# A change to a kernel

A Trainium2 kernel in Tile. Each change is traced through the code before it is run; then its result is given, and at the end why.

## The inputs

From the reference program:

~~~python
D_MODEL = 1024
BATCH = 1
SEQ = 1024
DEPTH = 2
RET_HEADS = 4
RET_HEAD_DIM = 128
RET_CHUNK = 128
DSA_HEADS = 8
DSA_HEAD_DIM = 64
DSA_PATTERNS = ((128, 1), (512, 4), (2048, 16))
DSA_BLOCK = 128
T5_BUCKETS = 32
T5_MAX_DIST = 2048
MLSTM_HEADS = 4
MLSTM_HEAD_DIM = 256
MLSTM_CHUNK = 128
MLSTM_CONV = 4
D_FF = 2816
FFN_CONV = 3
LN_EPS = 1e-5
DEEPNORM_ALPHA = (2.0 * DEPTH) ** 0.25
DEEPNORM_BETA = (8.0 * DEPTH) ** -0.25
N_EVEN = (DEPTH + 1) // 2
N_ODD = DEPTH // 2
RET_W = RET_HEADS * RET_HEAD_DIM
DSA_W = DSA_HEADS * DSA_HEAD_DIM
MIX_W_EVEN = RET_W + DSA_W
EVEN_IN = 4 * RET_W + 3 * DSA_W
EVEN_SPLITS = (RET_W, 2 * RET_W, 3 * RET_W, 4 * RET_W, 4 * RET_W + DSA_W, 4 * RET_W + 2 * DSA_W)
MLSTM_W = MLSTM_HEADS * MLSTM_HEAD_DIM
ODD_IN = 4 * MLSTM_W + 2 * MLSTM_HEADS
ODD_SPLITS = (2 * MLSTM_W, 3 * MLSTM_W, 4 * MLSTM_W)
kernel_name = "hybrid_retention_dilated_mlstm_deepnorm"
_drawn_inputs = setup_inputs
def setup_inputs(seed: int = 0) -> dict:
    key = jax.random.key(seed)
    ks = jax.random.split(key, 16)
    f32 = jnp.float32
    def nrm(k, shape, scale):
        return jax.random.normal(k, shape, f32) * scale
    d_in = D_MODEL ** -0.5
    x = nrm(ks[0], (BATCH, SEQ, D_MODEL), 1.0)
    even_scale = np.ones(EVEN_IN, np.float32)
    even_scale[2 * RET_W:3 * RET_W] = DEEPNORM_BETA
    even_scale[4 * RET_W + 2 * DSA_W:] = DEEPNORM_BETA
    even_w_in = nrm(ks[1], (N_EVEN, D_MODEL, EVEN_IN), d_in) * jnp.asarray(even_scale)
    even_w_out = nrm(ks[2], (N_EVEN, MIX_W_EVEN, D_MODEL), MIX_W_EVEN ** -0.5 * DEEPNORM_BETA)
    rel_bias = nrm(ks[3], (T5_BUCKETS, DSA_HEADS), 0.5)
    odd_scale = np.ones(ODD_IN, np.float32)
    odd_scale[2 * MLSTM_W:3 * MLSTM_W] = DEEPNORM_BETA
    odd_w_in = nrm(ks[4], (N_ODD, D_MODEL, ODD_IN), d_in) * jnp.asarray(odd_scale)
    i_bias = nrm(ks[5], (N_ODD, MLSTM_HEADS), 0.1)
    f_bias = jnp.linspace(3.0, 6.0, MLSTM_HEADS, dtype=f32) + nrm(ks[6], (N_ODD, MLSTM_HEADS), 0.1)
    odd_gate_b = jnp.concatenate([i_bias, f_bias], axis=-1)
    odd_conv_w = nrm(ks[7], (N_ODD, MLSTM_CONV, 2 * MLSTM_W), MLSTM_CONV ** -0.5)
    odd_w_out = nrm(ks[8], (N_ODD, MLSTM_W, D_MODEL), MLSTM_W ** -0.5 * DEEPNORM_BETA)
    ffn_w_up = nrm(ks[9], (DEPTH, D_MODEL, 2 * D_FF), d_in * DEEPNORM_BETA)
    ffn_conv_w = nrm(ks[10], (DEPTH, FFN_CONV, D_FF), FFN_CONV ** -0.5)
    ffn_conv_b = nrm(ks[11], (DEPTH, D_FF), 0.02)
    ffn_w_down = nrm(ks[12], (DEPTH, D_FF, D_MODEL), D_FF ** -0.5 * DEEPNORM_BETA)
    ln_g = 1.0 + nrm(ks[13], (DEPTH, 2, D_MODEL), 0.02)
    ln_b = nrm(ks[14], (DEPTH, 2, D_MODEL), 0.02)
    return {"x": x, "even_w_in": even_w_in, "even_w_out": even_w_out, "rel_bias": rel_bias, "odd_w_in": odd_w_in, "odd_gate_b": odd_gate_b, "odd_conv_w": odd_conv_w, "odd_w_out": odd_w_out, "ffn_w_up": ffn_w_up, "ffn_conv_w": ffn_conv_w, "ffn_conv_b": ffn_conv_b, "ffn_w_down": ffn_w_down, "ln_g": ln_g, "ln_b": ln_b}
def setup_inputs(seed=0):
    import zlib
    import numpy as np
    out = dict(_drawn_inputs(seed))
    spreads = {}
    factors = {'rel_bias': 7.818, 'odd_conv_w': 42.984, 'ffn_conv_b': 8.0, 'odd_w_out': 2.743}
    for name, (base, spread) in spreads.items():
        noise = np.random.default_rng([zlib.crc32(name.encode()), seed]).standard_normal(out[name].shape)
        drawn = base * np.exp(spread * noise) if base else spread * noise
        out[name] = __import__('jax').numpy.asarray(drawn.astype(out[name].dtype))
    for name, factor in factors.items():
        out[name] = (out[name] * factor).astype(out[name].dtype)
    return out
~~~

## The kernel

This version passes the check below. Parts that the changes do not touch are left out, as marked.

~~~python
import math
from contextlib import ExitStack
import numpy as np
import concourse.bass as bass
import concourse.tile as tile
from concourse import mybir
from concourse.masks import make_identity
F32 = mybir.dt.float32
F32R = mybir.dt.float32r
AF = mybir.ActivationFunctionType
ALU = mybir.AluOpType
PSUM = bass.MemoryType.PSUM
DRAM = bass.MemoryType.DRAM
P = 128
S = 1024
D = 1024
NT = S // P
KT = D // P
HALF = 512
DEPTH = 2
RET_HEADS = 4
DSA_HEADS = 8
ML_HEADS = 4
ML_DIM = 256
D_FF = 2816
NF = D_FF // P
EPS = 1e-5
ALPHA = (2.0 * DEPTH) ** 0.25
BIG = 1.0e30
VLEN = S + P - 1
GROUP = 3
LAG = 2
def shape_tables():
# ... lines 34 to 43 left out
    scale = f32(d) ** f32(-0.5)
# ... lines 45 to 49 left out
    cd = [float(x) for x in np.exp(lg * f32(P))]
    maskt = np.where(rel >= 0, 0.0, -BIG).astype(f32)
    sel = np.zeros((P, ML_HEADS * P), f32)
    for h in range(ML_HEADS):
        sel[h, h * P:(h + 1) * P] = 1.0
    ret = np.concatenate([ctab, stab, dec, qw, kw], 1).astype(f32)
    odd = np.concatenate([maskt, sel, -sel], 1).astype(f32)
    delta = S - 1 - np.arange(VLEN)
    n = np.maximum(delta, 0)
    large = 16 + (np.log(np.maximum(n, 1).astype(f32) / f32(16)) / f32(math.log(2048 / 16)) * f32(16)).astype(np.int32)
    bucket = np.where(n < 16, n, np.minimum(large, 31))
    times = ((delta >= 0) & (delta <= 128)).astype(int)
# ... lines 62 to 71 left out
class Trunk:
    def __init__(self, tc, ctx, cd):
        self.tc, self.nc, self.ctx, self.cd = tc, tc.nc, ctx, cd
        pool = lambda name, **kw: ctx.enter_context(tc.tile_pool(name=name, **kw))
        self.const = pool("const", bufs=1)
        self.opp = pool("opp", bufs=1)
        self.rawp = pool("rawp", bufs=3)
        self.wp = pool("wp", bufs=3)
        self.xp = pool("xp", bufs=8)
        self.small = pool("small", bufs=6)
        self.pj = pool("pj", bufs=2, space=PSUM)
        self.sm = pool("sm", bufs=4, space=PSUM)
        self.dram = pool("dram", bufs=1, space=DRAM)
        nc = self.nc
        self.ident = self.const.tile([P, P], F32, name="ident")
        make_identity(nc, self.ident)
        self.half = self.const.tile([P, 1], F32, name="half")
        nc.gpsimd.memset(self.half, -0.5)
        self.op_hi = self.opp.tile([P, KT, S], F32R, name="op_hi")
        self.op_lo = self.opp.tile([P, KT, S], F32R, name="op_lo")
    def pst(self, name="sm"):
        return self.sm.tile([P, HALF], F32, name=name, tag="sm")
    def split(self, raw, shape, tag, pool=None):
        nc, pool = self.nc, pool or self.wp
        hi = pool.tile(shape, F32R, name=f"{tag}h", tag=f"{tag}h")
        lo = pool.tile(shape, F32R, name=f"{tag}l", tag=f"{tag}l")
        nc.scalar.copy(out=hi, in_=raw)
        nc.vector.tensor_sub(out=lo, in0=raw, in1=hi)
        return hi, lo
    def cols(self, w, c0):
        raw = self.rawp.tile([P, KT, P], F32, name="raw", tag="raw")
        self.nc.sync.dma_start(out=raw, in_=w[:, c0:c0 + P].rearrange("(k p) c -> p k c", p=P))
        return self.split(raw, [P, KT, P], "w")
    def project(self, hl, name="pj"):
        nc = self.nc
        hi, lo = hl
        ps = self.pj.tile([P, S], F32, name=name, tag="pj")
        for h in range(2):
            c = slice(h * HALF, (h + 1) * HALF)
            for k in range(KT):
                nc.tensor.matmul(ps[:, c], lhsT=hi[:, k, :], rhs=self.op_hi[:, k, c], start=k == 0, stop=False)
                nc.tensor.matmul(ps[:, c], lhsT=hi[:, k, :], rhs=self.op_lo[:, k, c], start=False, stop=False)
                nc.tensor.matmul(ps[:, c], lhsT=lo[:, k, :], rhs=self.op_hi[:, k, c], start=False, stop=k == KT - 1)
        return ps
    def to_operand(self, xt, t):
        nc = self.nc
        c = slice(t * P, (t + 1) * P)
        for g in range(2):
            ps = self.pst("xT")
            for j in range(4):
                k = 4 * g + j
                nc.tensor.transpose(out=ps[:, j * P:(j + 1) * P], in_=xt[:, k * P:(k + 1) * P], identity=self.ident)
            v = ps.rearrange("p (j c) -> p j c", c=P)
            nc.scalar.copy(out=self.op_hi[:, 4 * g:4 * g + 4, c], in_=v)
            nc.vector.tensor_sub(out=self.op_lo[:, 4 * g:4 * g + 4, c], in0=v, in1=self.op_hi[:, 4 * g:4 * g + 4, c])
    def row_table(self, src, n, name):
        nc = self.nc
        rows = self.const.tile([P, P], F32, name=f"{name}_rows")
        for r0, ap in src:
            nc.sync.dma_start(out=rows[r0:r0 + ap.shape[0], :], in_=ap)
        ps = self.pst("rows")
        nc.tensor.transpose(out=ps[:, 0:n], in_=rows[0:n, :], identity=self.ident[0:n, 0:n])
        out = self.const.tile([P, n], F32, name=name)
        nc.vector.tensor_copy(out=out, in_=ps[:, 0:n])
        return out
    def rstd(self, var, n):
        nc = self.nc
        ve = self.small.tile([P, n], F32, name="ve", tag=f"ve{n}")
        nc.vector.tensor_scalar_add(out=ve, in0=var, scalar1=EPS)
        r = self.small.tile([P, n], F32, name="rs", tag=f"rs{n}")
        nc.gpsimd.tensor_tensor(out=r, in0=ve, in1=self.half.to_broadcast([P, n]), op=ALU.pow)
        return r
    def norm_tile(self, x, gb):
        nc = self.nc
        st = self.small.tile([P, 12], F32, name="st", tag="st")
        for h in range(2):
            nc.vector.bn_stats(out=st[:, 6 * h:6 * h + 6], in_=x[:, h * HALF:(h + 1) * HALF])
        mv = self.small.tile([P, 2], F32, name="mv", tag="mv")
        nc.vector.bn_aggr(out=mv, in_=st)
        r = self.rstd(mv[:, 1:2], 1)
        nm = self.small.tile([P, 1], F32, name="nm", tag="nm")
        nc.vector.tensor_scalar(out=nm, in0=mv[:, 0:1], scalar1=r, scalar2=-1.0, op0=ALU.mult, op1=ALU.mult)
        nc.scalar.activation(out=x, in_=x, func=AF.Identity, scale=r, bias=nm)
        nc.vector.tensor_mul(out=x, in0=x, in1=gb[0])
        nc.vector.tensor_add(out=x, in0=x, in1=gb[1])
    def load_gb(self, pool, tag, g, b):
        out = []
        for ap in (g, b):
            t = pool.tile([P, D], F32, name="gb", tag=tag)
            self.nc.sync.dma_start(out=t, in_=ap.partition_broadcast(P))
            out.append(t)
        return out
    def mixer_out(self, y, w_out, x_dram, gb_of, x_after):
        nc, tc = self.nc, self.tc
        with tc.tile_pool(name="outw", bufs=4) as dp, tc.tile_pool(name="outg", bufs=2) as gp:
            gb = self.load_gb(gp, "gb", *gb_of)
            for h in range(2):
                c = slice(h * HALF, (h + 1) * HALF)
                for k in range(KT):
                    nc.scalar.copy(out=self.op_hi[:, k, c], in_=y[k][:, c])
                    nc.vector.tensor_sub(out=self.op_lo[:, k, c], in0=y[k][:, c], in1=self.op_hi[:, k, c])
            xs = [None] * NT
            for dh in range(2):
                dc = slice(dh * HALF, (dh + 1) * HALF)
                w = []
                for kk in range(KT // 2):
                    raw = self.rawp.tile([P, 2, HALF], F32, name="raw", tag="raw")
                    nc.sync.dma_start(out=raw, in_=w_out[2 * kk * P:(2 * kk + 2) * P, dc].rearrange("(k p) c -> p k c", p=P))
                    w.append(self.split(raw, [P, 2, HALF], "d", dp))
                for t in range(NT):
                    tt = slice(t * P, (t + 1) * P)
                    if dh == 0:
                        xs[t] = self.xp.tile([P, D], F32, name="xs", tag="xs")
                        nc.sync.dma_start(out=xs[t], in_=x_dram[tt, :])
                    ps = self.pst("mix")
                    for k in range(KT):
                        hi, lo = w[k // 2]
                        hi, lo = hi[:, k % 2, :], lo[:, k % 2, :]
                        nc.tensor.matmul(ps, lhsT=self.op_hi[:, k, tt], rhs=hi, start=k == 0, stop=False)
                        nc.tensor.matmul(ps, lhsT=self.op_hi[:, k, tt], rhs=lo, start=False, stop=False)
                        nc.tensor.matmul(ps, lhsT=self.op_lo[:, k, tt], rhs=hi, start=False, stop=k == KT - 1)
                    nc.vector.scalar_tensor_tensor(out=xs[t][:, dc], in0=xs[t][:, dc], scalar=ALPHA, in1=ps, op0=ALU.mult, op1=ALU.add)
                    if dh == 1:
                        self.norm_tile(xs[t], gb)
                        if t >= LAG:
                            self.to_operand(xs[t - LAG], t - LAG)
            for t in range(NT - LAG, NT):
                self.to_operand(xs[t], t)
        return xs
    def ffn(self, layer, xs, w_up, conv_w, conv_b, w_down, gb_of, out):
        nc, tc = self.nc, self.tc
        with tc.tile_pool(name="act", bufs=4) as ap, tc.tile_pool(name="down", bufs=GROUP) as dp, \
                tc.tile_pool(name="tmp", bufs=3) as tp:
            par = self.row_table(
                [(0, conv_w.rearrange("k (f p) -> (k f) p", p=P)), (3 * NF, conv_b.rearrange("(f p) -> f p", p=P))],
                4 * NF, f"ffn{layer}")
            col = lambda k, f: par[:, k * NF + f:k * NF + f + 1]
            for g0 in range(0, NF, GROUP):
                fs = list(range(g0, min(g0 + GROUP, NF)))
                acts, downs = [], []
                for f in fs:
                    gate = self.project(self.cols(w_up, f * P), "gate")
                    t = tp.tile([P, S], F32, name="t", tag="t")
                    nc.scalar.activation(out=t, in_=gate, func=AF.Identity, scale=col(2, f), bias=col(3, f))
                    for s in (1, 2):
                        nc.vector.scalar_tensor_tensor(out=t[:, s:], in0=gate[:, :S - s], scalar=col(2 - s, f), in1=t[:, s:], op0=ALU.mult, op1=ALU.add)
                    nc.scalar.activation(out=t, in_=t, func=AF.Silu)
                    up = self.project(self.cols(w_up, D_FF + f * P), "up")
                    nc.vector.tensor_mul(out=t, in0=up, in1=t)
                    acts.append(self.split(t, [P, S], "a", ap))
                for f in fs:
                    raw = self.rawp.tile([P, D], F32, name="raw", tag="raw")
                    nc.sync.dma_start(out=raw, in_=w_down[f * P:(f + 1) * P, :])
                    downs.append(self.split(raw, [P, D], "d", dp))
                last = fs[-1] == NF - 1
                if last:
                    gb = self.load_gb(tp, "t", *gb_of)
                for t in range(NT):
                    tt = slice(t * P, (t + 1) * P)
                    for dh in range(2):
                        dc = slice(dh * HALF, (dh + 1) * HALF)
                        ps = self.pst("dn")
                        for j in range(len(fs)):
                            (ah, al), (wh, wl) = acts[j], downs[j]
                            nc.tensor.matmul(ps, lhsT=ah[:, tt], rhs=wh[:, dc], start=j == 0, stop=False)
                            nc.tensor.matmul(ps, lhsT=ah[:, tt], rhs=wl[:, dc], start=False, stop=False)
                            nc.tensor.matmul(ps, lhsT=al[:, tt], rhs=wh[:, dc], start=False, stop=j == len(fs) - 1)
                        if g0 == 0:
                            nc.vector.scalar_tensor_tensor(out=xs[t][:, dc], in0=xs[t][:, dc], scalar=ALPHA, in1=ps, op0=ALU.mult, op1=ALU.add)
                        else:
                            nc.vector.tensor_add(out=xs[t][:, dc], in0=xs[t][:, dc], in1=ps)
                    if last:
                        self.norm_tile(xs[t], gb)
                        nc.sync.dma_start(out=out[tt, :], in_=xs[t])
                        if layer + 1 < DEPTH and t >= LAG:
                            self.to_operand(xs[t - LAG], t - LAG)
                if last and layer + 1 < DEPTH:
                    for t in range(NT - LAG, NT):
                        self.to_operand(xs[t], t)
    def even_mixer(self, w_in, rel_bias, t_onehot, t_nlog, t_ret):
        nc, tc = self.nc, self.tc
        y = [None] * KT
        vd = self.dram.tile([DSA_HEADS, VLEN], F32, name="vd")
        with tc.tile_pool(name="u", bufs=8) as up:
            with tc.tile_pool(name="bias0", bufs=1) as bp:
                rb = bp.tile([32, DSA_HEADS], F32, name="rb")
                oh = bp.tile([32, VLEN], F32, name="oh")
                nl = bp.tile([DSA_HEADS, VLEN], F32, name="nl")
                nc.scalar.dma_start(out=rb, in_=rel_bias)
                nc.scalar.dma_start(out=oh, in_=t_onehot)
                nc.scalar.dma_start(out=nl, in_=t_nlog)
                for c0 in range(0, VLEN, HALF):
                    n = min(HALF, VLEN - c0)
                    ps = self.pst("bias")
                    nc.tensor.matmul(ps[0:DSA_HEADS, 0:n], lhsT=rb, rhs=oh[:, c0:c0 + n], start=True, stop=True)
                    nc.vector.scalar_tensor_tensor(out=nl[:, c0:c0 + n], in0=ps[0:DSA_HEADS, 0:n], scalar=-1.0, in1=nl[:, c0:c0 + n], op0=ALU.mult, op1=ALU.add)
                nc.scalar.dma_start(out=vd, in_=nl)
            with tc.tile_pool(name="dsa", bufs=1) as dp:
                for pair in range(DSA_HEADS // 2):
                    y[4 + pair] = self.dsa_pair(pair, w_in, up, dp, vd)
            with tc.tile_pool(name="ret", bufs=1) as rp:
                tab = rp.tile([P, 2 * S + 2 * RET_HEADS * P + RET_HEADS], F32, name="rtab")
                nc.sync.dma_start(out=tab, in_=t_ret)
                for h in range(RET_HEADS):
                    y[h] = self.ret_head(h, w_in, up, rp, tab)
        return y
    def to_tokens(self, src, dst_of):
        nc = self.nc
        for t0 in range(0, NT, 4):
            ps = self.pst("tok")
            for j in range(4):
                nc.tensor.transpose(out=ps[:, j * P:(j + 1) * P], in_=src[:, (t0 + j) * P:(t0 + j + 1) * P], identity=self.ident)
            nc.vector.tensor_copy(out=dst_of(t0), in_=ps.rearrange("p (j c) -> p j c", c=P))
    def dsa_pair(self, pair, w_in, up, dp, vd):
# ... lines 286 to 288 left out
        ps = self.project(self.cols(w_in, base + pair * P), "qd")
        qT = up.tile([P, S], F32, name="qT", tag="u")
        c3 = lambda a: a.rearrange("p (n c) -> p n c", c=P)
        nc.scalar.mul(out=c3(qT), in_=c3(ps)[:, :, ::-1], mul=-0.125)
        ps = self.project(self.cols(w_in, base + w + pair * P), "kd")
        kT = up.tile([P, S], F32, name="kT", tag="u")
        nc.vector.tensor_copy(out=kT, in_=ps)
        ps = self.project(self.cols(w_in, base + 2 * w + pair * P), "vd")
        vT = up.tile([P, S], F32, name="vT", tag="u")
        nc.scalar.copy(out=vT, in_=ps)
        v = up.tile([P, NT, P], F32, name="v", tag="u")
        self.to_tokens(vT, lambda t0: v[:, t0:t0 + 4, :])
        y = self.xp.tile([P, S], F32, name="yd", tag="xs")
        bias = []
        for hh in range(2):
            bt = dp.tile([P, S], F32, name="bias", tag="bias", bufs=2)
# ... lines 305 to 308 left out
        probs, pts = {}, {}
        def logits(i):
            n = P * (i + 1)
            ps = [self.pj.tile([P, S], F32, name="s", tag="pj") for _ in heads]
# ... lines 313 to 316 left out
            for hh in range(2):
                p = dp.tile([P, S], F32, name="p", tag="p", bufs=3)
                mn = self.small.tile([P, 1], F32, name="mn", tag="mn")
# ... lines 320 to 322 left out
                den = self.small.tile([P, 1], F32, name="den", tag="den")
                nc.scalar.activation(out=p[:, 0:n], in_=p[:, 0:n], func=AF.Exp, scale=-1.0, bias=mn, accum_out=den)
                rd = self.small.tile([P, 1], F32, name="rd", tag="rd")
# ... lines 326 to 328 left out
        def transposed(i):
            for hh in range(2):
                p = probs[i, hh]
                pt = pts[i, hh] = dp.tile([P, NT, P], F32, name="pt", tag="pt", bufs=4)
                for j0 in range(0, i + 1, 4):
                    nj = min(4, i + 1 - j0)
                    ps = self.pst("pT")
                    for j in range(j0, j0 + nj):
                        nc.tensor.transpose(out=ps[:, (j - j0) * P:(j - j0 + 1) * P], in_=p[:, j * P:(j + 1) * P], identity=self.ident)
                    eng = nc.scalar.copy if (hh + j0 // 4) % 2 else nc.vector.tensor_copy
                    eng(out=pt[:, j0:j0 + nj, :], in_=ps[:, 0:nj * P].rearrange("p (j c) -> p j c", c=P))
        def values(i):
            if i % 4 == 0:
                pts["o"] = self.pst("o")
            ps = pts["o"][:, (i % 4) * P:(i % 4 + 1) * P]
            for j in range(i + 1):
                for hh, hp in enumerate(heads):
                    nc.tensor.matmul(ps[hp, :], lhsT=v[:, j, hp], rhs=pts[i, hh][:, j, :], start=j == 0, stop=j == i)
            if i % 4 == 3:
                nc.scalar.copy(out=c3(y[:, (i - 3) * P:(i + 1) * P]), in_=c3(pts["o"])[:, :, ::-1])
# ... lines 349 to 356 left out
    def ret_head(self, h, w_in, up, rp, tab):
# ... lines 358 to 363 left out
        def rotated(c0, name):
            ps = self.project(self.cols(w_in, c0 + h * P), name)
            out = up.tile([P, S], F32, name=f"{name}T", tag="u")
            sw = up.tile([P, S], F32, name="sw", tag="u")
            nc.vector.tensor_mul(out=out, in0=ps, in1=ctab)
            nc.scalar.copy(out=sw[0:64, :], in_=ps[64:P, :])
            nc.scalar.copy(out=sw[64:P, :], in_=ps[0:64, :])
            nc.vector.tensor_mul(out=sw, in0=sw, in1=stab)
            nc.vector.tensor_add(out=out, in0=out, in1=sw)
            return out
        kT = rotated(w, "k")
        ps = self.project(self.cols(w_in, 2 * w + h * P), "vr")
        vT = up.tile([P, S], F32, name="vT", tag="u")
        nc.scalar.copy(out=vT, in_=ps)
        v = up.tile([P, NT, P], F32, name="v", tag="u")
        self.to_tokens(vT, lambda t0: v[:, t0:t0 + 4, :])
        qT = rotated(0, "q")
        qTw = up.tile([P, S], F32, name="qTw", tag="u")
        c3 = lambda a: a.rearrange("p (n c) -> p n c", c=P)
        nc.vector.tensor_mul(out=c3(qTw), in0=c3(qT), in1=qw.unsqueeze(1).to_broadcast([P, NT, P]))
        ps = self.project(self.cols(w_in, 3 * w + h * P), "g")
        gate = up.tile([P, S], F32, name="gate", tag="u")
        nc.scalar.activation(out=gate, in_=ps, func=AF.Silu)
        y = self.xp.tile([P, S], F32, name="yr", tag="xs")
        r_prev = None
        for b in range(2):
            bc = slice(b * HALF, (b + 1) * HALF)
            kt = rp.tile([P, 4, P], F32, name="kt", tag="kt", bufs=2)
# ... lines 392 to 400 left out
            sT = rp.tile([P, 4, P], F32, name="sT", tag="sT", bufs=2)
# ... lines 402 to 407 left out
            for j in range(4):
# ... lines 409 to 414 left out
                if n < NT - 1:
                    r = rp.tile([P, P], F32, name="r", tag="r", bufs=3)
# ... lines 417 to 421 left out
            st = self.small.tile([P, 4, 6], F32, name="str", tag="str")
            mv = self.small.tile([P, 4, 2], F32, name="mvr", tag="mvr")
# ... lines 424 to 427 left out
            yn = rp.tile([P, 4, P], F32, name="yn", tag="yn", bufs=2)
# ... lines 429 to 435 left out
    def odd_gates(self, w_in, gate_b, t_odd, up, gp):
        nc = self.nc
        H = ML_HEADS
        g0 = 4 * ML_HEADS * ML_DIM
        tab = gp.tile([P, (1 + 2 * H) * P], F32, name="otab")
        nc.sync.dma_start(out=tab, in_=t_odd)
        raw = self.rawp.tile([P, KT, P], F32, name="raw", tag="raw")
        nc.gpsimd.memset(raw, 0.0)
        for r0, c0 in ((0, g0), (32, g0 + H)):
            nc.sync.dma_start(out=raw[:, :, r0:r0 + H], in_=w_in[:, c0:c0 + H].rearrange("(k p) c -> p k c", p=P))
        gbias = gp.tile([P, 1], F32, name="gbias")
        nc.sync.dma_start(out=gbias[0:H, :], in_=gate_b[0:H].unsqueeze(1))
        nc.sync.dma_start(out=gbias[32:32 + H, :], in_=gate_b[H:2 * H].unsqueeze(1))
        ps = self.project(self.split(raw, [P, KT, P], "w"), "gates")
        lo, mid = slice(0, H), slice(32, 32 + H)
        row = lambda n: up.tile([P, S], F32, name=n, tag="u")
        li, f, e = row("li"), row("f"), row("e")
# ... lines 453 to 463 left out
        G = row("G")
# ... lines 465 to 468 left out
        mx = gp.tile([P, S], F32, name="mx")
        nc.vector.tensor_tensor_scan(out=mx[lo], data0=m[lo], data1=G[lo], initial=0.0, op0=ALU.add, op1=ALU.max)
        mp = gp.tile([H, NT], F32, name="mp")
# ... lines 472 to 476 left out
        last = gp.tile([H, NT], F32, name="last")
# ... lines 478 to 484 left out
        gt = gp.tile([P, NT, 4, H], F32, name="gt")
# ... lines 486 to 490 left out
        aold = gp.tile([P, H, NT], F32, name="aold")
        ps = self.pst("aold")
        for h in range(H):
            nc.tensor.matmul(ps[:, h * NT:(h + 1) * NT], lhsT=tab[0:H, (1 + h) * P:(2 + h) * P], rhs=last, start=True, stop=True)
        nc.vector.tensor_copy(out=aold, in_=ps[:, 0:H * NT].rearrange("p (h n) -> p h n", h=H))
        return tab, mx, gt, aold
    def conv_silu(self, ps, out, par, f, n, taps):
        nc = self.nc
        col = lambda k: par[:, k * n + f:k * n + f + 1]
        nc.scalar.activation(out=out, in_=ps, func=AF.Copy, scale=col(taps - 1))
        for s in range(1, taps):
            nc.vector.scalar_tensor_tensor(out=out[:, s:], in0=ps[:, :S - s], scalar=col(taps - 1 - s), in1=out[:, s:], op0=ALU.mult, op1=ALU.add)
        nc.scalar.activation(out=out, in_=out, func=AF.Silu)
    def odd_mixer(self, w_in, gate_b, conv_w, t_odd):
        nc, tc = self.nc, self.tc
        y = []
        par = self.row_table([(0, conv_w.rearrange("k (f p) -> (k f) p", p=P))], 64, "oddconv")
        with tc.tile_pool(name="ou", bufs=9) as up, tc.tile_pool(name="og", bufs=1) as gp:
            gates = self.odd_gates(w_in, gate_b, t_odd, up, gp)
            for h in range(ML_HEADS):
                y += self.ml_head(h, w_in, par, gates, up, gp)
        return y
    def ml_head(self, h, w_in, par, gates, up, gp):
        nc = self.nc
        tab, mx, gt, aold = gates
        H, W = ML_HEADS, ML_HEADS * ML_DIM
        c3 = lambda a: a.rearrange("p (n c) -> p n c", c=P)
        qk = []
        for part in range(2):
            for d in range(2):
                f = part * 8 + 2 * h + d
                ps = self.project(self.cols(w_in, f * P), "qk")
                t = up.tile([P, S], F32, name="qk", tag="u")
# ... lines 524 to 526 left out
        v = gp.tile([P, NT, ML_DIM + 1], F32, name="v", tag="v")
        nc.gpsimd.memset(v[:, :, ML_DIM:], 1.0)
        for d in range(2):
            ps = self.project(self.cols(w_in, 2 * W + (2 * h + d) * P), "vm")
            vT = up.tile([P, S], F32, name="vT", tag="u")
            nc.scalar.copy(out=vT, in_=ps)
            self.to_tokens(vT, lambda t0: v[:, t0:t0 + 4, d * P:(d + 1) * P])
        og, y = [], []
        for d in range(2):
            ps = self.project(self.cols(w_in, 3 * W + (2 * h + d) * P), "om")
            o = up.tile([P, S], F32, name="og", tag="u")
            nc.scalar.activation(out=o, in_=ps, func=AF.Sigmoid)
            og.append(o)
            y.append(self.xp.tile([P, S], F32, name="ym", tag="xs"))
        state = None
        for b in range(2):
            bc = slice(b * HALF, (b + 1) * HALF)
            ps = self.pst("mxb")
            nc.tensor.matmul(ps, lhsT=tab[0:H, (1 + H + h) * P:(2 + H + h) * P], rhs=mx[0:H, bc], start=True, stop=True)
            E = gp.tile([P, 4, P], F32, name="E", tag="E", bufs=2)
# ... lines 547 to 555 left out
            yb = gp.tile([P, 4, ML_DIM], F32, name="yb", tag="yb")
            for j in range(4):
                n = 4 * b + j
                c = slice(n * P, (n + 1) * P)
                num = gp.tile([P, ML_DIM + 1], F32, name="num", tag="num", bufs=2)
# ... lines 561 to 571 left out
                den = self.small.tile([P, 1], F32, name="dm", tag="dm")
# ... lines 573 to 575 left out
                rd = self.small.tile([P, 1], F32, name="rm", tag="rm")
                nc.vector.reciprocal(out=rd, in_=den)
                nc.vector.tensor_scalar_mul(out=yb[:, j, :], in0=num[:, 0:ML_DIM], scalar1=rd)
                if n < NT - 1:
# ... lines 580 to 582 left out
                    kt = gp.tile([P, ML_DIM], F32, name="ktm", tag="ktm", bufs=2)
                    nc.scalar.activation(out=kt, in_=ps[:, 0:ML_DIM], func=AF.Copy, scale=gt[:, n, 2, h:h + 1])
                    new = gp.tile([P, 2, ML_DIM + 1], F32, name="state", tag="state", bufs=2)
# ... lines 586 to 599 left out
def build(tc, a, cd, stages=("even", "ffn0", "odd", "ffn1")):
    nc = tc.nc
    with ExitStack() as ctx:
        m = Trunk(tc, ctx, cd)
        x0 = a["x"][0]
        out = a["out"][0]
        x2 = m.dram.tile([S, D], F32, name="x2")
        for t in range(NT):
            xt = m.xp.tile([P, D], F32, name="x0", tag="xs")
            nc.sync.dma_start(out=xt, in_=x0[t * P:(t + 1) * P, :])
            m.to_operand(xt, t)
        ln = lambda l, i: (a["ln_g"][l, i], a["ln_b"][l, i])
        y = m.even_mixer(a["even_w_in"][0], a["rel_bias"], a["t_onehot"], a["t_nlog"], a["t_ret"])
        xs = m.mixer_out(y, a["even_w_out"][0], x0, ln(0, 0), None)
        m.ffn(0, xs, a["ffn_w_up"][0], a["ffn_conv_w"][0], a["ffn_conv_b"][0], a["ffn_w_down"][0], ln(0, 1), x2)
        y = m.odd_mixer(a["odd_w_in"][0], a["odd_gate_b"][0], a["odd_conv_w"][0], a["t_odd"])
        xs = m.mixer_out(y, a["odd_w_out"][0], x2, ln(1, 0), None)
        m.ffn(1, xs, a["ffn_w_up"][1], a["ffn_conv_w"][1], a["ffn_conv_b"][1], a["ffn_w_down"][1], ln(1, 1), out)
_INS = ["x", "even_w_in", "even_w_out", "rel_bias", "odd_w_in", "odd_gate_b", "odd_conv_w", "odd_w_out",
        "ffn_w_up", "ffn_conv_w", "ffn_conv_b", "ffn_w_down", "ln_g", "ln_b"]
def kernel(**inputs):
    import concourse.bacc as bacc
    from concourse.bass_utils import run_bass_kernel_spmd
    tables, cd = shape_tables()
    nc = bacc.Bacc("TRN2", target_bir_lowering=False, num_devices=1)
    arrays, aps = {}, {}
    for name, arr in [(n, inputs[n]) for n in _INS] + list(tables.items()):
        arr = np.ascontiguousarray(arr)
        arrays[f"in_{name}"] = arr
        aps[name] = nc.dram_tensor(f"in_{name}", arr.shape, mybir.dt.from_np(arr.dtype), kind="ExternalInput").ap()
    aps["out"] = nc.dram_tensor("out_0", (1, S, D), F32, kind="ExternalOutput").ap()
    with tile.TileContext(nc) as tc:
        build(tc, aps, cd)
    r = run_bass_kernel_spmd(nc, [arrays], core_ids=[0])
    return r.results[0]["out_0"]
~~~

## The check

Each version is built for the chip and then run in the instruction-level simulator with its race detector on. The run must end, and the outputs must be finite and agree with the reference within bounds. A version can fail by a data race, a semaphore race, a deadlock, NaN or inf, wrong values, a read of memory that it has not written, or a refusal by the build. The simulator fills memory that was never written with NaN and refuses most reads of bytes that still belong to an earlier tile. Tile gives a tile its slot at its first write; tiles of one tag take their slots in the order in which the code first writes them, while other ready work may be reordered; a deadlock over slots is found when the kernel is built. The race detector takes semaphore waits and drains, with what follows from them, as order. Queue order serves between TensorE's matmuls and transposes, except in the row-tile case below; on another engine it does not order a compute instruction's write after an earlier compute instruction's read, whatever the distance. It also counts as data races, when nothing orders them, two engines on one PSUM bank and 32-partition quadrant, reads included; two matmuls from different row tiles of one tiling mode into one bank and quadrant; and two Pool instructions in which different Q7 cores both read or both write the same 16 partitions, the cores being counted from each operand's start partition. A wait on an engine's compute instruction covers its earlier compute instructions. Most reads of SBUF or PSUM bytes last written under another tensor's name are refused, padding included.

## Change 1, to the kernel above

~~~diff
--- before.py
+++ after.py
@@ -1,5 +1,5 @@
 import math
-from contextlib import ExitStack
+from contextlib import ExitStack, contextmanager
 import numpy as np
 import concourse.bass as bass
 import concourse.tile as tile
@@ -53,7 +53,7 @@
     for h in range(ML_HEADS):
         sel[h, h * P:(h + 1) * P] = 1.0
     ret = np.concatenate([ctab, stab, dec, qw, kw], 1).astype(f32)
-    odd = np.concatenate([maskt, sel, -sel], 1).astype(f32)
+    odd = np.concatenate([maskt, sel], 1).astype(f32)
     delta = S - 1 - np.arange(VLEN)
     n = np.maximum(delta, 0)
     large = 16 + (np.log(np.maximum(n, 1).astype(f32) / f32(16)) / f32(math.log(2048 / 16)) * f32(16)).astype(np.int32)
@@ -75,12 +75,10 @@
         pool = lambda name, **kw: ctx.enter_context(tc.tile_pool(name=name, **kw))
         self.const = pool("const", bufs=1)
         self.opp = pool("opp", bufs=1)
-        self.rawp = pool("rawp", bufs=3)
-        self.wp = pool("wp", bufs=3)
+        self.rawp = pool("rawp", bufs=4)
+        self.wp = pool("wp", bufs=7)
         self.xp = pool("xp", bufs=8)
         self.small = pool("small", bufs=6)
-        self.pj = pool("pj", bufs=2, space=PSUM)
-        self.sm = pool("sm", bufs=4, space=PSUM)
         self.dram = pool("dram", bufs=1, space=DRAM)
         nc = self.nc
         self.ident = self.const.tile([P, P], F32, name="ident")
@@ -89,6 +87,13 @@
         nc.gpsimd.memset(self.half, -0.5)
         self.op_hi = self.opp.tile([P, KT, S], F32R, name="op_hi")
         self.op_lo = self.opp.tile([P, KT, S], F32R, name="op_lo")
+    @contextmanager
+    def psum(self, wide, narrow):
+        with ExitStack() as ctx:
+            if wide:
+                self.pj = ctx.enter_context(self.tc.tile_pool(name="pj", bufs=wide, space=PSUM))
+            self.sm = ctx.enter_context(self.tc.tile_pool(name="sm", bufs=narrow, space=PSUM))
+            yield
     def pst(self, name="sm"):
         return self.sm.tile([P, HALF], F32, name=name, tag="sm")
     def split(self, raw, shape, tag, pool=None):
@@ -98,21 +103,27 @@
         nc.scalar.copy(out=hi, in_=raw)
         nc.vector.tensor_sub(out=lo, in0=raw, in1=hi)
         return hi, lo
+    def split_slab(self, raw):
+        return [self.split(raw[:, 4 * b:4 * b + 4, :], [P, 4, P], "w") for b in range(2)]
     def cols(self, w, c0):
         raw = self.rawp.tile([P, KT, P], F32, name="raw", tag="raw")
         self.nc.sync.dma_start(out=raw, in_=w[:, c0:c0 + P].rearrange("(k p) c -> p k c", p=P))
-        return self.split(raw, [P, KT, P], "w")
-    def project(self, hl, name="pj"):
-        nc = self.nc
-        hi, lo = hl
+        return self.split_slab(raw)
+    def project(self, slab, name="pj"):
+        nc = self.nc
         ps = self.pj.tile([P, S], F32, name=name, tag="pj")
         for h in range(2):
             c = slice(h * HALF, (h + 1) * HALF)
-            for k in range(KT):
-                nc.tensor.matmul(ps[:, c], lhsT=hi[:, k, :], rhs=self.op_hi[:, k, c], start=k == 0, stop=False)
-                nc.tensor.matmul(ps[:, c], lhsT=hi[:, k, :], rhs=self.op_lo[:, k, c], start=False, stop=False)
-                nc.tensor.matmul(ps[:, c], lhsT=lo[:, k, :], rhs=self.op_hi[:, k, c], start=False, stop=k == KT - 1)
+            for b in range(2):
+                self.product(ps[:, c], slab[b], (self.op_hi[:, 4 * b:4 * b + 4, c], self.op_lo[:, 4 * b:4 * b + 4, c]), b == 0, b == 1)
         return ps
+    def product(self, ps, a, b, start, stop):
+        nc = self.nc
+        (ah, al), (bh, bl) = a, b
+        for k in range(4):
+            nc.tensor.matmul(ps, lhsT=ah[:, k, :], rhs=bh[:, k, :], start=start and k == 0, stop=False)
+            nc.tensor.matmul(ps, lhsT=ah[:, k, :], rhs=bl[:, k, :], start=False, stop=False)
+            nc.tensor.matmul(ps, lhsT=al[:, k, :], rhs=bh[:, k, :], start=False, stop=stop and k == 3)
     def to_operand(self, xt, t):
         nc = self.nc
         c = slice(t * P, (t + 1) * P)
@@ -149,11 +160,8 @@
         mv = self.small.tile([P, 2], F32, name="mv", tag="mv")
         nc.vector.bn_aggr(out=mv, in_=st)
         r = self.rstd(mv[:, 1:2], 1)
-        nm = self.small.tile([P, 1], F32, name="nm", tag="nm")
-        nc.vector.tensor_scalar(out=nm, in0=mv[:, 0:1], scalar1=r, scalar2=-1.0, op0=ALU.mult, op1=ALU.mult)
-        nc.scalar.activation(out=x, in_=x, func=AF.Identity, scale=r, bias=nm)
-        nc.vector.tensor_mul(out=x, in0=x, in1=gb[0])
-        nc.vector.tensor_add(out=x, in0=x, in1=gb[1])
+        nc.vector.scalar_tensor_tensor(out=x, in0=x, scalar=mv[:, 0:1], in1=gb[0], op0=ALU.subtract, op1=ALU.mult)
+        nc.vector.scalar_tensor_tensor(out=x, in0=x, scalar=r, in1=gb[1], op0=ALU.mult, op1=ALU.add)
     def load_gb(self, pool, tag, g, b):
         out = []
         for ap in (g, b):
@@ -193,50 +201,157 @@
                     nc.vector.scalar_tensor_tensor(out=xs[t][:, dc], in0=xs[t][:, dc], scalar=ALPHA, in1=ps, op0=ALU.mult, op1=ALU.add)
                     if dh == 1:
                         self.norm_tile(xs[t], gb)
+                        nc.sync.dma_start(out=x_after[tt, :], in_=xs[t])
                         if t >= LAG:
                             self.to_operand(xs[t - LAG], t - LAG)
             for t in range(NT - LAG, NT):
                 self.to_operand(xs[t], t)
-        return xs
-    def ffn(self, layer, xs, w_up, conv_w, conv_b, w_down, gb_of, out):
+    def combine(self, cp, tp):
+        nc = self.nc
+        q = lambda kh, th: tuple(o[:, 4 * kh:4 * kh + 4, th * HALF:(th + 1) * HALF] for o in (self.op_hi, self.op_lo))
+        b11, b21, b12, b22 = q(0, 0), q(1, 0), q(0, 1), q(1, 1)
+        new = lambda n: tuple(cp.tile([P, 4, HALF], F32R, name=f"{n}{i}") for i in "hl")
+        t1, t2, t3 = new("t1"), new("t2"), new("t3")
+        for k in range(4):
+            eng = nc.vector if k % 2 else nc.gpsimd
+            at = lambda o, i: o[i][:, k, :]
+            tmp = lambda n: tp.tile([P, HALF], F32, name=n, tag="s")
+            def put(dst, v):
+                nc.scalar.copy(out=at(dst, 0), in_=v)
+                eng.tensor_sub(out=at(dst, 1), in0=v, in1=at(dst, 0))
+            v1, v, e = tmp("v1"), tmp("v"), tmp("e")
+            eng.tensor_sub(out=v1, in0=at(b12, 0), in1=at(b11, 0))
+            eng.tensor_sub(out=e, in0=at(b12, 1), in1=at(b11, 1))
+            eng.tensor_add(out=v1, in0=v1, in1=e)
+            put(t1, v1)
+            eng.tensor_sub(out=v, in0=at(b22, 0), in1=v1)
+            eng.tensor_add(out=v, in0=v, in1=at(b22, 1))
+            put(t2, v)
+            v3, e = tmp("v3"), tmp("e")
+            eng.tensor_sub(out=v3, in0=at(b22, 0), in1=at(b12, 0))
+            eng.tensor_sub(out=e, in0=at(b22, 1), in1=at(b12, 1))
+            eng.tensor_add(out=v3, in0=v3, in1=e)
+            put(t3, v3)
+            eng.tensor_sub(out=v, in0=at(b21, 0), in1=v)
+            eng.tensor_add(out=v, in0=v, in1=at(b21, 1))
+            put(b12, v)
+        return b11, b21, b22, t1, t2, t3, b12
+    def pair_raw(self, w, c0):
+        raws = []
+        for b in range(2):
+            raw = self.rawp.tile([P, 4, 2 * P], F32, name="raw", tag="raw")
+            self.nc.sync.dma_start(out=raw, in_=w[4 * b * P:4 * (b + 1) * P, c0:c0 + 2 * P].rearrange("(k p) c -> p k c", p=P))
+            raws.append(raw)
+        return [[raws[b][:, :, a * P:(a + 1) * P] for b in range(2)] for a in range(2)]
+    def pair_direct(self, w, c0, out):
+        nc = self.nc
+        A = self.pair_raw(w, c0)
+        for a in range(2):
+            slab = [self.split(A[a][b], [P, 4, P], "w") for b in range(2)]
+            for th in range(2):
+                c = slice(th * HALF, (th + 1) * HALF)
+                ps = self.pst("up")
+                for b in range(2):
+                    self.product(ps, slab[b], (self.op_hi[:, 4 * b:4 * b + 4, c], self.op_lo[:, 4 * b:4 * b + 4, c]), b == 0, b == 1)
+                nc.scalar.copy(out=out[a][:, c], in_=ps)
+    def pair_seven(self, w, c0, out, B, tp):
+        nc = self.nc
+        b11, b21, b22, t1, t2, t3, nt4 = B
+        A = self.pair_raw(w, c0)
+        part = lambda v: self.split(v, [P, 4, P], "w")
+        tmp = lambda n: tp.tile([P, 4, P], F32, name=n, tag="s")
+        first, second = slice(0, HALF), slice(HALF, S)
+        s1, s2, s3 = tmp("s1"), tmp("s2"), tmp("s3")
+        nc.gpsimd.tensor_add(out=s1, in0=A[1][0], in1=A[1][1])
+        nc.gpsimd.tensor_sub(out=s2, in0=s1, in1=A[0][0])
+        nc.gpsimd.tensor_sub(out=s3, in0=A[0][0], in1=A[1][0])
+        X, Y, Z = self.pst("px"), self.pst("py"), self.pst("pz")
+        keep = lambda n: tp.tile([P, HALF], F32, name=n, tag="c")
+        self.product(X, part(A[0][0]), b11, True, True)
+        c1 = keep("c1")
+        nc.scalar.copy(out=c1, in_=X)
+        self.product(Y, part(s2), t2, True, True)
+        u2 = keep("u2")
+        nc.vector.tensor_add(out=u2, in0=c1, in1=Y)
+        self.product(X, part(A[0][1]), b21, False, True)
+        nc.scalar.copy(out=out[0][:, first], in_=X)
+        self.product(Y, part(s3), t3, False, True)
+        u3 = keep("u3")
+        nc.vector.tensor_add(out=u3, in0=c1, in1=Y)
+        s4 = tmp("s4")
+        nc.gpsimd.tensor_sub(out=s4, in0=A[0][1], in1=s2)
+        self.product(Z, part(s1), t1, True, True)
+        nc.vector.tensor_add(out=out[1][:, second], in0=u3, in1=Z)
+        self.product(Y, part(A[1][1]), nt4, False, True)
+        nc.vector.tensor_add(out=out[1][:, first], in0=c1, in1=Y)
+        self.product(Z, part(s4), b22, False, True)
+        nc.vector.tensor_add(out=out[0][:, second], in0=u2, in1=Z)
+    def ffn(self, layer, x_dram, w_up, conv_w, conv_b, w_down, gb_of, out):
         nc, tc = self.nc, self.tc
-        with tc.tile_pool(name="act", bufs=4) as ap, tc.tile_pool(name="down", bufs=GROUP) as dp, \
-                tc.tile_pool(name="tmp", bufs=3) as tp:
-            par = self.row_table(
-                [(0, conv_w.rearrange("k (f p) -> (k f) p", p=P)), (3 * NF, conv_b.rearrange("(f p) -> f p", p=P))],
-                4 * NF, f"ffn{layer}")
-            col = lambda k, f: par[:, k * NF + f:k * NF + f + 1]
-            for g0 in range(0, NF, GROUP):
-                fs = list(range(g0, min(g0 + GROUP, NF)))
+        par = self.row_table(
+            [(0, conv_w.rearrange("k (f p) -> (k f) p", p=P)), (3 * NF, conv_b.rearrange("(f p) -> f p", p=P))],
+            4 * NF, f"ffn{layer}")
+        col = lambda k, f: par[:, k * NF + f:k * NF + f + 1]
+        act = self.act
+        tile4 = lambda n: self.xp.tile([P, S], F32, name=n, tag="xs")
+        with tc.tile_pool(name="comb", bufs=1) as cp, tc.tile_pool(name="tmp", bufs=3) as tp:
+            B = None
+            def pair(c0, out):
+                if B is None:
+                    self.pair_direct(w_up, c0, out)
+                else:
+                    self.pair_seven(w_up, c0, out, B, tp)
+            for f0 in range(0, NF, 2):
+                g, ts, u = [], [], []
+                g = [tile4("g") for _ in range(2)]
+                pair(f0 * P, g)
+                for i in range(2):
+                    f = f0 + i
+                    t = tile4("t")
+                    nc.scalar.activation(out=t, in_=g[i], func=AF.Identity, scale=col(2, f), bias=col(3, f))
+                    for s in (1, 2):
+                        nc.vector.scalar_tensor_tensor(out=t[:, s:], in0=g[i][:, :S - s], scalar=col(2 - s, f), in1=t[:, s:], op0=ALU.mult, op1=ALU.add)
+                    nc.scalar.activation(out=t, in_=t, func=AF.Silu)
+                    ts.append(t)
+                u = [tile4("u") for _ in range(2)]
+                pair(D_FF + f0 * P, u)
+                for i in range(2):
+                    nc.gpsimd.tensor_mul(out=u[i], in0=u[i], in1=ts[i])
+                    nc.sync.dma_start(out=act[f0 + i], in_=u[i])
+                if B is None:
+                    B = self.combine(cp, tp)
+        with tc.tile_pool(name="act", bufs=6) as ap, tc.tile_pool(name="gb", bufs=2) as gp:
+            gb = self.load_gb(gp, "gb", *gb_of)
+            sizes = [GROUP] * (NF // GROUP)
+            sizes[-1] += NF % GROUP
+            f0 = 0
+            xs = []
+            for t in range(NT):
+                xs.append(tile4("xs"))
+                nc.sync.dma_start(out=xs[t], in_=x_dram[t * P:(t + 1) * P, :])
+            for n in sizes:
+                fs = list(range(f0, f0 + n))
+                f0 += n
                 acts, downs = [], []
                 for f in fs:
-                    gate = self.project(self.cols(w_up, f * P), "gate")
-                    t = tp.tile([P, S], F32, name="t", tag="t")
-                    nc.scalar.activation(out=t, in_=gate, func=AF.Identity, scale=col(2, f), bias=col(3, f))
-                    for s in (1, 2):
-                        nc.vector.scalar_tensor_tensor(out=t[:, s:], in0=gate[:, :S - s], scalar=col(2 - s, f), in1=t[:, s:], op0=ALU.mult, op1=ALU.add)
-                    nc.scalar.activation(out=t, in_=t, func=AF.Silu)
-                    up = self.project(self.cols(w_up, D_FF + f * P), "up")
-                    nc.vector.tensor_mul(out=t, in0=up, in1=t)
-                    acts.append(self.split(t, [P, S], "a", ap))
-                for f in fs:
+                    raw = self.rawp.tile([P, S], F32, name="raw", tag="raw")
+                    nc.sync.dma_start(out=raw, in_=act[f])
+                    acts.append(self.split(raw, [P, S], "a", ap))
                     raw = self.rawp.tile([P, D], F32, name="raw", tag="raw")
                     nc.sync.dma_start(out=raw, in_=w_down[f * P:(f + 1) * P, :])
-                    downs.append(self.split(raw, [P, D], "d", dp))
+                    downs.append([self.split(raw[:, h * HALF:(h + 1) * HALF], [P, HALF], "w") for h in range(2)])
                 last = fs[-1] == NF - 1
-                if last:
-                    gb = self.load_gb(tp, "t", *gb_of)
                 for t in range(NT):
                     tt = slice(t * P, (t + 1) * P)
                     for dh in range(2):
                         dc = slice(dh * HALF, (dh + 1) * HALF)
                         ps = self.pst("dn")
                         for j in range(len(fs)):
-                            (ah, al), (wh, wl) = acts[j], downs[j]
-                            nc.tensor.matmul(ps, lhsT=ah[:, tt], rhs=wh[:, dc], start=j == 0, stop=False)
-                            nc.tensor.matmul(ps, lhsT=ah[:, tt], rhs=wl[:, dc], start=False, stop=False)
-                            nc.tensor.matmul(ps, lhsT=al[:, tt], rhs=wh[:, dc], start=False, stop=j == len(fs) - 1)
-                        if g0 == 0:
+                            (ah, al), (wh, wl) = acts[j], downs[j][dh]
+                            nc.tensor.matmul(ps, lhsT=ah[:, tt], rhs=wh, start=j == 0, stop=False)
+                            nc.tensor.matmul(ps, lhsT=ah[:, tt], rhs=wl, start=False, stop=False)
+                            nc.tensor.matmul(ps, lhsT=al[:, tt], rhs=wh, start=False, stop=j == len(fs) - 1)
+                        if fs[0] == 0:
                             nc.vector.scalar_tensor_tensor(out=xs[t][:, dc], in0=xs[t][:, dc], scalar=ALPHA, in1=ps, op0=ALU.mult, op1=ALU.add)
                         else:
                             nc.vector.tensor_add(out=xs[t][:, dc], in0=xs[t][:, dc], in1=ps)
@@ -252,7 +367,7 @@
         nc, tc = self.nc, self.tc
         y = [None] * KT
         vd = self.dram.tile([DSA_HEADS, VLEN], F32, name="vd")
-        with tc.tile_pool(name="u", bufs=8) as up:
+        with tc.tile_pool(name="u", bufs=7) as up:
             with tc.tile_pool(name="bias0", bufs=1) as bp:
                 rb = bp.tile([32, DSA_HEADS], F32, name="rb")
                 oh = bp.tile([32, VLEN], F32, name="oh")
@@ -329,7 +444,7 @@
         def transposed(i):
             for hh in range(2):
                 p = probs[i, hh]
-                pt = pts[i, hh] = dp.tile([P, NT, P], F32, name="pt", tag="pt", bufs=4)
+                pt = pts[i, hh] = dp.tile([P, NT, P], F32, name="pt", tag="pt", bufs=3)
                 for j0 in range(0, i + 1, 4):
                     nj = min(4, i + 1 - j0)
                     ps = self.pst("pT")
@@ -437,7 +552,7 @@
         nc = self.nc
         H = ML_HEADS
         g0 = 4 * ML_HEADS * ML_DIM
-        tab = gp.tile([P, (1 + 2 * H) * P], F32, name="otab")
+        tab = gp.tile([P, (1 + H) * P], F32, name="otab")
         nc.sync.dma_start(out=tab, in_=t_odd)
         raw = self.rawp.tile([P, KT, P], F32, name="raw", tag="raw")
         nc.gpsimd.memset(raw, 0.0)
@@ -446,7 +561,7 @@
         gbias = gp.tile([P, 1], F32, name="gbias")
         nc.sync.dma_start(out=gbias[0:H, :], in_=gate_b[0:H].unsqueeze(1))
         nc.sync.dma_start(out=gbias[32:32 + H, :], in_=gate_b[H:2 * H].unsqueeze(1))
-        ps = self.project(self.split(raw, [P, KT, P], "w"), "gates")
+        ps = self.project(self.split_slab(raw), "gates")
         lo, mid = slice(0, H), slice(32, 32 + H)
         row = lambda n: up.tile([P, S], F32, name=n, tag="u")
         li, f, e = row("li"), row("f"), row("e")
@@ -493,6 +608,7 @@
         for h in range(H):
             nc.tensor.matmul(ps[:, h * NT:(h + 1) * NT], lhsT=tab[0:H, (1 + h) * P:(2 + h) * P], rhs=last, start=True, stop=True)
         nc.vector.tensor_copy(out=aold, in_=ps[:, 0:H * NT].rearrange("p (h n) -> p h n", h=H))
+        nc.vector.tensor_scalar_mul(out=mx[lo], in0=mx[lo], scalar1=-1.0)
         return tab, mx, gt, aold
     def conv_silu(self, ps, out, par, f, n, taps):
         nc = self.nc
@@ -505,7 +621,7 @@
         nc, tc = self.nc, self.tc
         y = []
         par = self.row_table([(0, conv_w.rearrange("k (f p) -> (k f) p", p=P))], 64, "oddconv")
-        with tc.tile_pool(name="ou", bufs=9) as up, tc.tile_pool(name="og", bufs=1) as gp:
+        with tc.tile_pool(name="ou", bufs=8) as up, tc.tile_pool(name="og", bufs=1) as gp:
             gates = self.odd_gates(w_in, gate_b, t_odd, up, gp)
             for h in range(ML_HEADS):
                 y += self.ml_head(h, w_in, par, gates, up, gp)
@@ -542,8 +658,8 @@
         for b in range(2):
             bc = slice(b * HALF, (b + 1) * HALF)
             ps = self.pst("mxb")
-            nc.tensor.matmul(ps, lhsT=tab[0:H, (1 + H + h) * P:(2 + H + h) * P], rhs=mx[0:H, bc], start=True, stop=True)
-            E = gp.tile([P, 4, P], F32, name="E", tag="E", bufs=2)
+            nc.tensor.matmul(ps, lhsT=tab[0:H, (1 + h) * P:(2 + h) * P], rhs=mx[0:H, bc], start=True, stop=True)
+            E = gp.tile([P, 4, P], F32, name="E", tag="E", bufs=1)
             nc.vector.tensor_tensor(out=E, in0=c3(ps), in1=tab[:, 0:P].unsqueeze(1).to_broadcast([P, 4, P]), op=ALU.add)
             for j in range(4):
                 nc.scalar.activation(out=E[:, j, :], in_=E[:, j, :], func=AF.Exp, bias=gt[:, 4 * b + j, 0, h:h + 1])
@@ -597,24 +713,30 @@
                     nc.tensor.transpose(out=ps[:, j * P:(j + 1) * P], in_=yb[:, j, d * P:(d + 1) * P], identity=self.ident)
                 nc.vector.tensor_mul(out=y[d][:, bc], in0=ps, in1=og[d][:, bc])
         return y
-def build(tc, a, cd, stages=("even", "ffn0", "odd", "ffn1")):
+def build(tc, a, cd):
     nc = tc.nc
     with ExitStack() as ctx:
         m = Trunk(tc, ctx, cd)
         x0 = a["x"][0]
         out = a["out"][0]
-        x2 = m.dram.tile([S, D], F32, name="x2")
-        for t in range(NT):
-            xt = m.xp.tile([P, D], F32, name="x0", tag="xs")
-            nc.sync.dma_start(out=xt, in_=x0[t * P:(t + 1) * P, :])
-            m.to_operand(xt, t)
+        x1, x2 = (m.dram.tile([S, D], F32, name=n) for n in ("x1", "x2"))
+        m.act = m.dram.tile([NF, P, S], F32, name="act")
         ln = lambda l, i: (a["ln_g"][l, i], a["ln_b"][l, i])
-        y = m.even_mixer(a["even_w_in"][0], a["rel_bias"], a["t_onehot"], a["t_nlog"], a["t_ret"])
-        xs = m.mixer_out(y, a["even_w_out"][0], x0, ln(0, 0), None)
-        m.ffn(0, xs, a["ffn_w_up"][0], a["ffn_conv_w"][0], a["ffn_conv_b"][0], a["ffn_w_down"][0], ln(0, 1), x2)
-        y = m.odd_mixer(a["odd_w_in"][0], a["odd_gate_b"][0], a["odd_conv_w"][0], a["t_odd"])
-        xs = m.mixer_out(y, a["odd_w_out"][0], x2, ln(1, 0), None)
-        m.ffn(1, xs, a["ffn_w_up"][1], a["ffn_conv_w"][1], a["ffn_conv_b"][1], a["ffn_w_down"][1], ln(1, 1), out)
+        ffn = lambda l, dst: m.ffn(l, x1, a["ffn_w_up"][l], a["ffn_conv_w"][l], a["ffn_conv_b"][l], a["ffn_w_down"][l], ln(l, 1), dst)
+        with m.psum(2, 4):
+            for t in range(NT):
+                xt = m.xp.tile([P, D], F32, name="x0", tag="xs")
+                nc.sync.dma_start(out=xt, in_=x0[t * P:(t + 1) * P, :])
+                m.to_operand(xt, t)
+            y = m.even_mixer(a["even_w_in"][0], a["rel_bias"], a["t_onehot"], a["t_nlog"], a["t_ret"])
+            m.mixer_out(y, a["even_w_out"][0], x0, ln(0, 0), x1)
+        with m.psum(0, 8):
+            ffn(0, x2)
+        with m.psum(2, 4):
+            y = m.odd_mixer(a["odd_w_in"][0], a["odd_gate_b"][0], a["odd_conv_w"][0], a["t_odd"])
+            m.mixer_out(y, a["odd_w_out"][0], x2, ln(1, 0), x1)
+        with m.psum(0, 8):
+            ffn(1, out)
 _INS = ["x", "even_w_in", "even_w_out", "rel_bias", "odd_w_in", "odd_gate_b", "odd_conv_w", "odd_w_out",
         "ffn_w_up", "ffn_conv_w", "ffn_conv_b", "ffn_w_down", "ln_g", "ln_b"]
 def kernel(**inputs):
~~~

### Trace

1. Hunks in order.
- Imports: `contextmanager`. The `odd` table loses `-sel`, so it is `(1 + H) * P` wide.
- Pools: `rawp` 3→4, `wp` 3→7; `pj` and `sm` move into `psum(wide, narrow)`.
- `split_slab`, `project`, `product`: weight halves `[P, 4, P]` under tags `wh`, `wl`.
- `norm_tile`: two `scalar_tensor_tensor` replace four instructions; `nm` goes.
- `mixer_out` stores `xs[t]` to `x_after`. `combine`, `pair_raw`, `pair_direct`, `pair_seven` are new.
- `ffn`: up part per pair into DRAM `act`; down part reloads `act` and `x_dram`, with `downs` halves in tag `w` and `sizes` for the groups.
- `u` 8→7, `pt` 4→3, `ou` 9→8, `E` 2→1; `otab` narrower; `mx[lo]` negated at the end of `odd_gates`.
- `build`: DRAM tiles `x1`, `x2`, `act`; PSUM contexts (2,4) and (0,8).

2. PSUM room. (2,4): two `[P, S]` fp32 tiles of 2 banks, plus 4 of one bank, make 8. (0,8): 8 banks. `ffn`, `row_table` and `to_operand` call only `pst`, so the absent `pj` is not touched. Fits exactly.

3. SBUF in bytes. op 65536, raw 16384, wp 7·2·2048 = 28672, xp 32768: 143360. const: 512 + 32 + 2·(512 + 352) + 512 + 256 = 3040. small, printed tags padded to 32: 512·6 = 3072. Base 149472.
- ffn up part: comb 6·8192 = 49152, `s` and `c` 12288: 210912.
- ffn down part: act 6·2·4096 = 49152, gb 8192: 206816.
- dsa: u 28672, bias, p, pt 8·4096: 210912.
- odd: ou 32768; og printed 30080 (otab 2560, gbias 32, mx 4096, mp and last 64, gt 512, aold 128, v 8224, E 2048, yb 4096, num 2112, ktm 2048, state 4160): 212320.
The limit is about 208 KiB (224 − 16 KiB). The old odd total, on the same printed tiles, is 212472. All fit, on the printed tiles.

4. Is the seven-product algebra right? A[a][b] has output half a and contraction half b; b11, b21, b12, b22 are (k half, token half). t1 = b12 − b11, t2 = b22 − t1, t3 = b22 − b12, nt4 = b21 − t2. X holds P1, then + A01·b21: `out[0][:, first]` correct. Y holds s2·t2, then + s3·t3, then + A11·nt4: u3 = c1 + P6 + P7, `out[1][:, first]` = u3 − A11(t2 − b21). Z holds s1·t1, then + s4·b22: `out[1][:, second]` = u3 + P5, `out[0][:, second]` = u2 + P5 + P3. This is the Winograd form. Values agree.

5. Does `product(X, ..., False, True)` after a stop add? The Trainium skill's PSUM page says that a matmul without `first_mm` adds where the bit is set, that `last_mm` changes nothing, and that a synchronised read in mid-group is allowed. Each `pst` is a whole bank, so no other group clears it. Closed by `self.sm.tile([P, HALF], F32, ...)`.

6. Does `combine` clobber b12 too early? `put(b12, v)` writes row k only; row k of b12 was read by v1, e, v3 and the second e earlier in the same trip, and both `pair_direct` calls precede it. Tile records the write after read. Later pairs use no b12. Operands are rebuilt by `to_operand` at the end of layer 0.

7. Tag `s`, 3 slots. In `combine` first writes go v1, e, v, v3, e. When the second e is written, v, v3 and e live; v1 and the first e have been released. In `pair_seven`, s4 comes after `part(s3)` has been coded, so s3's slot can be had; even s1's is freed by `part(s1)`, which needs nothing from s4. Tag `c`: c1, u2, u3 in 3 slots, with no further tile in a call. No block here.

8. Pool operands in the new code: raw, s tiles, op, comb tiles, t/u tiles are all SBUF starting at partition 0, so the same cores serve the same partitions. The PSUM reads in `pair_seven` are on `nc.scalar` and `nc.vector`, one PSUM input each. Legal.

9. Tag `xs`, 8 slots: a trip has g 2, t 2, u 2. The next trip's g take the two spares and its t the freed g. In the down part eight `xs` take all eight, after the u stores. `mixer_out` takes slots as the y tiles are consumed into op first. Fine.

10. Tag `wh`/`wl`, 7 slots. `project` and `pair_direct` hold two at a time, `pair_seven` one per product. The down part holds more: `downs.append([self.split(raw[:, h * HALF:(h + 1) * HALF], [P, HALF], "w") for h in range(2)])`, two per f. `sizes = [GROUP] * (NF // GROUP)` is seven 3s, and `sizes[-1] += NF % GROUP` adds 22 % 3 = 1: [3,3,3,3,3,3,4]. First and middle groups: 3·2 = 6 ≤ 7. The last group (f = 18..21): 4·2 = 8 > 7. `acts` needs 4 of 6.

11. Can the eighth, f21's second half, still get a slot? The first seven, f18h0 to f21h0, are each read in every t from 0 to 7. The h0 tiles are released only after `dn` (t=7, dh=0); the h1 tiles of f18 to f20 only after (7, 1), which itself needs the eighth. So the eighth waits for (7, 0) to finish, while (0, 1) with j = 3 waits for the eighth.

12. May the scheduler run all dh = 0 work first? The `sm` tag has 8 banks: seven half-done dh = 1 tiles (t = 0..6) and one bank cycling through dh = 0 would just reach (7, 0), if nothing else were in that tag. In layer 0 something is: `if layer + 1 < DEPTH and t >= LAG: self.to_operand(xs[t - LAG], t - LAG)`. At t = 2 it makes two `xT` tiles of tag `sm`, first written in code order before `dn` (3, 0). `xT` transposes `xs[0]` after `norm_tile(xs[0])`, which reads both halves, so it needs (0, 1) complete.

13. The cycle: `dn` (7, 0) comes after the `xT` of t = 2; that `xT` needs norm of xs[0]; that needs `dn` (0, 1); that needs f21h1; that needs a `wh` slot; that needs `dn` (7, 0). No member has another way out, since no other work holds or frees `wh` slots here. Layer 1 has no `to_operand`, and could squeeze by on step 12's count, but layer 0 comes first.

14. Remaining places: `mx[lo]` is negated after `last` fed `aold`, and the `mxb` product now uses `sel`, giving −mx; the hidden lines of `ml_head` and `odd_gates` could read mx otherwise and are not guessed at. `norm_tile`: (x − mean)·g, then ·r + b, equal to the old. `x1` and `act` are DRAM tiles written before they are read, under one name each.

15. Weighing: one certain fault, independent of the schedule under the rule of first writes in code order: the last down group of layer 0 wants 8 slots of a 7-slot tag. It would be met when slots are assigned at build, ahead of any values. The forecast is a deadlock.

Verdict before the run: it deadlocks (chance of passing: 5 in 100).

### Result

The version deadlocked.

~~~text
DeadlockException: Deadlock detected!
Tile wh_9598 (needed by I-9600, InstTensorCopy from kernel.py::103) is waiting for a slot of tag 'wh' (without tag= or offset=, a tile's tag is its name) of pool 'wp' (bufs=7); all of that tag's slots are held by wh_9546, wh_9550, wh_9562, wh_9566, wh_9578, wh_9582, wh_9594.
Tile raw_10307 (needed by I-10308, InstDMACopy from kernel.py::110) is waiting for a slot of tag 'raw' (without tag= or offset=, a tile's tag is its name) of pool 'rawp' (bufs=4); all of that tag's slots are held by raw_10057, raw_10177, raw_10242, raw_9592.
If the tiles on a line above must be live at the same time, raise bufs= for their tag or give some of them another tag.
  line 753, in kernel: with tile.TileContext(nc) as tc:
~~~

## Trying a fix

Steps 10 to 13 found it: the seven `wh` holders are f18h0 to f21h0, and `wh_9598` is f21h1; `raw_10307` waits only downstream. An eighth `wp` slot costs 4096 bytes, taking odd to 216416 against about 212,800, so the group must shrink.

~~~diff
--- before.py
+++ after.py
@@ -323,6 +323,5 @@
         with tc.tile_pool(name="act", bufs=6) as ap, tc.tile_pool(name="gb", bufs=2) as gp:
             gb = self.load_gb(gp, "gb", *gb_of)
-            sizes = [GROUP] * (NF // GROUP)
-            sizes[-1] += NF % GROUP
+            sizes = [min(GROUP, NF - g0) for g0 in range(0, NF, GROUP)]
             f0 = 0
             xs = []
~~~

The sizes become seven 3s and a 1, so a group holds at most 6 of 7 `wh` slots and 3 of 6 activation slots. The last group still ends at f = 21, so `last` still triggers the norm and stores. No space total changes. The remaining risk is a fault the deadlock hid: slots of `ou` at 8 or uses of `mx` in left-out odd-layer lines, or values from the seven-product form. Chance of passing: 82 in 100.

The patched version stopped with an error in the simulator.

~~~text
RuntimeError: I-5301: start=False matmul into px_5258 outside an open accumulation group in that PSUM bank (none started, already stopped, or the data belongs to another group): missing start=True?
~~~

### A second try, on top of the first

The first fault is gone: the build ended, and the simulator now shows a second one that the deadlock hid. `px_5258` is X of `pair_seven`. `self.product(X, part(A[0][0]), b11, True, True)` closes its group at k == 3; after the copy to `c1`, `self.product(X, part(A[0][1]), b21, False, True)` adds with no group open, and `I-5301` is refused. Step 5 argued from the chip's written bits and missed this rule. The slip recurs three times: s3·t3 and A11·nt4 into Y, s4·b22 into Z. Leaving groups open would mean reading open groups, which this run does not show to be accepted. So each product must start its own group, and the sums that PSUM carried must come from SBUF: X from c1, P7 from u2, A11·nt4 from u3, Z by one more addition.

~~~diff
--- before.py
+++ after.py
@@ -274,17 +274,18 @@
         u2 = keep("u2")
         nc.vector.tensor_add(out=u2, in0=c1, in1=Y)
-        self.product(X, part(A[0][1]), b21, False, True)
-        nc.scalar.copy(out=out[0][:, first], in_=X)
-        self.product(Y, part(s3), t3, False, True)
+        self.product(X, part(A[0][1]), b21, True, True)
+        nc.vector.tensor_add(out=out[0][:, first], in0=c1, in1=X)
+        self.product(Y, part(s3), t3, True, True)
         u3 = keep("u3")
-        nc.vector.tensor_add(out=u3, in0=c1, in1=Y)
+        nc.vector.tensor_add(out=u3, in0=u2, in1=Y)
         s4 = tmp("s4")
         nc.gpsimd.tensor_sub(out=s4, in0=A[0][1], in1=s2)
         self.product(Z, part(s1), t1, True, True)
         nc.vector.tensor_add(out=out[1][:, second], in0=u3, in1=Z)
-        self.product(Y, part(A[1][1]), nt4, False, True)
-        nc.vector.tensor_add(out=out[1][:, first], in0=c1, in1=Y)
-        self.product(Z, part(s4), b22, False, True)
         nc.vector.tensor_add(out=out[0][:, second], in0=u2, in1=Z)
+        self.product(Y, part(A[1][1]), nt4, True, True)
+        nc.vector.tensor_add(out=out[1][:, first], in0=u3, in1=Y)
+        self.product(Z, part(s4), b22, True, True)
+        nc.vector.tensor_add(out=out[0][:, second], in0=out[0][:, second], in1=Z)
     def ffn(self, layer, x_dram, w_up, conv_w, conv_b, w_down, gb_of, out):
         nc, tc = self.nc, self.tc
~~~

Every product now opens and closes its own group, and each bank is read before the next product overwrites it, an order that Tile records across engines. The seven products and their sums stay the same: u2 = c1 + P6, u3 = u2 + P7. No tile or slot is added, and each Vector addition has one PSUM input. What remains is a fault in the later stages, in `mx` uses on left-out lines, or rounding. Chance of passing: 82 in 100.

The patched version passed the check.

The pass confirms both repairs: the build ends and the values agree; the patched version was not run on a chip. It cures the fault for the check, giving up the merged group (eight groups) and the sums in PSUM. "so the group must shrink" goes too far: 4096 bytes more in the down part alone give 210912, which fits. "must start its own group" is unproven: groups left open were not tried. "Every product" holds in `pair_seven`; `pair_direct` joins two.

## Why change 1 failed

A tile waits until a slot of its tag is released, as the first message says. Before the change each group had at most `GROUP` members, and `down` had `bufs=GROUP`, one slot per member.

The second fault is the simulator's rule, from the second message: in this kernel a `start=False` matmul needs an accumulation group still open in its bank. On the printed lines before the change, no matmul adds to a group after its stop. By the Trainium skill's PSUM page `last_mm` changes nothing on silicon, so a chip would add there: the second patch meets the simulator's rule and mends no fault of the chip.

On a chip. The build stops while the instructions are being ordered, so no program exists and nothing reaches a chip.

The trace in hindsight. Steps 10 to 13 decided the first result, and the deadlock hid a second fault. Step 5 asked the right question but answered it for the chip alone: its written bits would add after a stop, while the simulator refuses it. Steps 3 and 11 each contain a false statement. Step 3 says "The old odd total, on the same printed tiles, is 212472", but by the step's own counting op 65536, raw 12288, wp 24576, xp 32768, const 3040, small 3264 (with `nm`), ou 36864 and og 34176 (otab 4608, E 4096) sum to 212512. Step 11 ties the release of the `h1` tiles of f18 to f20 to the eighth tile, but their last reads are the j = 0 to 2 matmuls of `dn` (7, 1), which do not use it; those still come after `dn` (7, 0) in the tag's order, so the cycle stands. Step 14 left the hidden readers of `mx` open; the patched version keeps that negation and passes.

To carry over. When a group's size, the tiles each member takes of a tag, or the tag's `bufs` changes, multiply the largest group by the tiles per member and compare with `bufs`, counting tiles that stay live through the whole loop. Where more are wanted than there are slots, look for a release that does not depend on the tile that waits; without one the build deadlocks. For the simulator, check also that every `start=False` matmul that, like those here, is given only `start` and `stop` falls in a group of its bank that has been started and not yet stopped.
